# A change to a kernel

A Trainium2 kernel in Tile. Each change is traced through the code before it is run; then its result is given, and at the end why.

## The inputs

From the reference program:

~~~python
D_MODEL = 1024
BATCH = 1
SEQ = 256
DEPTH = 2
N_HEADS = 16
HEAD_DIM = D_MODEL // N_HEADS
Q_BLOCK = 128
MOBA_BLOCK = 256
MOBA_TOPK = 3
N_BUCKETS = 32
MAX_DISTANCE = 128
D_FF = 2816
N_EXPERTS = 8
TOP_K = 2
D_FF_EXPERT = 3584
N_DENSE = (DEPTH + 1) // 2
N_MOE = DEPTH // 2
RMS_EPS = 1e-6
NEG_BIG = -1e30
kernel_name = 'hybrid_stickbreak_moba_moe_block'
_drawn_inputs = setup_inputs
def setup_inputs(seed: int = 0) -> dict:
    key = jax.random.key(seed)
    ks = jax.random.split(key, 14)
    nrm = lambda k, shape, fan_in: jax.random.normal(k, shape, jnp.float32) * fan_in ** -0.5
    x = jax.random.normal(ks[0], (BATCH, SEQ, D_MODEL), jnp.float32)
    w_qkv = nrm(ks[1], (DEPTH, D_MODEL, 3 * D_MODEL), D_MODEL)
    w_o = nrm(ks[2], (DEPTH, D_MODEL, D_MODEL), D_MODEL)
    mixer_norm = 1.0 + 0.02 * jax.random.normal(ks[3], (DEPTH, D_MODEL), jnp.float32)
    ffn_norm = 1.0 + 0.02 * jax.random.normal(ks[4], (DEPTH, D_MODEL), jnp.float32)
    rel_bias = 0.5 * jax.random.normal(ks[5], (N_BUCKETS, N_HEADS), jnp.float32)
    w1 = nrm(ks[6], (N_DENSE, D_MODEL, D_FF), D_MODEL)
    w3 = nrm(ks[7], (N_DENSE, D_MODEL, D_FF), D_MODEL)
    w2 = nrm(ks[8], (N_DENSE, D_FF, D_MODEL), D_FF)
    router = nrm(ks[9], (N_MOE, D_MODEL, N_EXPERTS), D_MODEL)
    e_w1 = nrm(ks[10], (N_MOE, N_EXPERTS, D_MODEL, D_FF_EXPERT), D_MODEL)
    e_w3 = nrm(ks[11], (N_MOE, N_EXPERTS, D_MODEL, D_FF_EXPERT), D_MODEL)
    e_w2 = nrm(ks[12], (N_MOE, N_EXPERTS, D_FF_EXPERT, D_MODEL), D_FF_EXPERT)
    final_norm = 1.0 + 0.02 * jax.random.normal(ks[13], (D_MODEL,), jnp.float32)
    return {'x': x, 'w_qkv': w_qkv, 'w_o': w_o, 'mixer_norm': mixer_norm,
            'ffn_norm': ffn_norm, 'rel_bias': rel_bias, 'w1': w1, 'w3': w3, 'w2': w2,
            'router': router, 'e_w1': e_w1, 'e_w3': e_w3, 'e_w2': e_w2,
            'final_norm': final_norm}
def setup_inputs(seed=0):
    import zlib
    import numpy as np
    out = dict(_drawn_inputs(seed))
    spreads = {}
    factors = {}
    for name, (base, spread) in spreads.items():
        noise = np.random.default_rng([zlib.crc32(name.encode()), seed]).standard_normal(out[name].shape)
        drawn = base * np.exp(spread * noise) if base else spread * noise
        out[name] = __import__('jax').numpy.asarray(drawn.astype(out[name].dtype))
    for name, factor in factors.items():
        out[name] = (out[name] * factor).astype(out[name].dtype)
    return out
~~~

## The kernel

This version passes the check below.

~~~python
import collections
import math
from contextlib import ExitStack
import concourse.bass as bass
import concourse.tile as tile
from concourse import mybir
from concourse.bass import ds
from concourse._compat import with_exitstack
F32 = mybir.dt.float32
F32R = mybir.dt.float32r
BF16 = mybir.dt.bfloat16
AF = mybir.ActivationFunctionType
ALU = mybir.AluOpType
PSUM = bass.MemoryType.PSUM
P = 128
D = 1024
S = 256
NB = S // P
NC = D // P
NH = 16
DH = 64
DFF = 2816
NE = 8
DFE = 3584
FC = 512
EPS = 1e-6
BIG = 1e30
N_BUCKETS = 32
MAX_DISTANCE = 128
RING = 9
RING1, RING2, RING3 = 1, 4, 3
GRAN = 2048
HALF = GRAN // 2
NV = 384
WARM = 6
WARMS = 1, 1, 1
MIDDLE = 6
PUMPS = (7, 7), (7, 7), (7, 7), (7, 7), (2, 3), (2, 3), (1, 3), (2, 2), (2, 2)
@with_exitstack
def block_kernel(ctx: ExitStack, tc: tile.TileContext, x, w_qkv, w_o, mixer_norm, ffn_norm,
                 rel_bias, w1, w3, w2, router, e_w1, e_w3, e_w2, final_norm, onehot, out):
    nc = tc.nc
    nc.scalar.preload_act_table_set("natural_log_exp_and_others")
    const = ctx.enter_context(tc.tile_pool(name="const", bufs=1))
    ring = ctx.enter_context(tc.tile_pool(name="ring", bufs=RING))
    split = ctx.enter_context(tc.tile_pool(name="split", bufs=4))
    act = ctx.enter_context(tc.tile_pool(name="act", bufs=1))
    small = ctx.enter_context(tc.tile_pool(name="small", bufs=2))
    psp = ctx.enter_context(tc.tile_pool(name="psp", bufs=1, space=PSUM))
    dramp = ctx.enter_context(tc.tile_pool(name="dramp", bufs=1, space=bass.MemoryType.DRAM))
    bank = [psp.tile([P, FC], F32, name=f"bank{i}") for i in range(8)]
    jobs = []
    def cols(w, f0, fn, nk=4):
        v = w.rearrange("(c p) f -> p c f", p=P)
        for c in range(0, NC, nk):
            jobs.append((v[:, c:c + nk, f0:f0 + fn], nk, fn))
    def rows(w, f0, fn):
        v = w[f0:f0 + fn].rearrange("(p j) d -> p j d", p=P)
        for j in range(0, fn // P, 2):
            jobs.append((v[:, j:j + 2], 2, D))
    def orows(w, r0, n=FC):
        v = w[r0:r0 + n].rearrange("(c p) d -> p c d", p=P)
        for j in range(0, n // P, 2):
            jobs.append((v[:, j:j + 2], 2, D))
    fcs = [(0, DFF % FC)] + [(f, FC) for f in range(DFF % FC, DFF, FC)]
    ecs = [(f, min(FC, DFE - f)) for f in range(0, DFE, FC)]
    for layer in range(2):
        for g in range(2):
            for part in range(3):
                cols(w_qkv[layer], part * D + g * FC, FC, 2 if (layer, g, part) == (0, 0, 0) else 4)
        for g in range(2):
            orows(w_o[layer], g * 512)
        if layer == 0:
            for i, (f0, fn) in enumerate(fcs):
                cols(w1[0], f0, fn, 4 if fn == FC else 8)
                cols(w3[0], f0, fn, 4 if fn == FC else 8)
                if i:
                    orows(w2[0], *fcs[i - 1])
            orows(w2[0], *fcs[-1])
    prev = None
    for e in range(NE):
        for f0, fn in ecs:
            cols(e_w1[0, e], f0, fn)
            cols(e_w3[0, e], f0, fn)
            if prev is not None:
                rows(e_w2[0, prev[0]], prev[1], prev[2])
            prev = (e, f0, fn)
    tail = e_w2[0, prev[0]][prev[1]:].rearrange("(p j) d -> p j d", p=P)
    jobs.append((tail[:, :, :FC], 4, FC))
    jobs.append((tail[:, :2, FC:], 2, FC))
    jobs.append((tail[:, 2:, FC:], 2, FC))
    def behind(*pairs):
        for a, b in pairs:
            if b is not None:
                tc.add_manual_dep(a.ins, b.ins.name,
                                  mybir.DependencyInfo(mybir.DependencyClass.NoSync,
                                                       mybir.DependencyReason.DATA),
                                  reason="issue order")
    held, recent = [None, None], [None]
    loaded, n_loaded, n_used = [], [0], [0]
    slots_of = collections.deque([ring] * RING)
    def more_ring(name, n, side=None):
        pool = tc.tile_pool(name=name, bufs=n, side=side, reuse_waits="tile")
        slots_of.extendleft([ctx.enter_context(pool)] * n)
        load_ahead()
    def load_next():
        src, nk, fn = jobs[n_loaded[0]]
        pool = slots_of.popleft()
        slots_of.append(pool)
        t = pool.tile([P, GRAN], F32, name="raw")
        nc.sync.dma_start(t[:, :nk * fn].rearrange("p (c f) -> p c f", f=fn), src)
        loaded.append(t)
        n_loaded[0] += 1
    def load_ahead():
        while n_loaded[0] < min(n_used[0] + len(slots_of), len(jobs)):
            load_next()
    def stream(n, g=None, hold=(None, None), free=2):
        got = taken = 0
        while got < n:
            load_ahead()
            t = loaded[n_used[0]]
            _, nk, fn = jobs[n_used[0]]
            n_used[0] += 1
            k = min(nk, HALF // fn)
            for c0 in range(0, nk, k):
                wh = split.tile([P, HALF], F32R, name="wh")
                wl = split.tile([P, HALF], F32R, name="wl")
                m = k * fn
                src = t[:, c0 * fn:c0 * fn + m]
                if g is None:
                    i0 = nc.scalar.activation(wh[:, :m], src, AF.Copy)
                    i1 = nc.vector.tensor_sub(wl[:, :m], src, wh[:, :m].bitcast(F32))
                    if taken >= free:
                        behind((i0, hold[0]), (i1, hold[1]))
                else:
                    for c in range(k):
                        cs = slice(c * fn, (c + 1) * fn)
                        gc = gcol[:, g, got + c0 + c:got + c0 + c + 1]
                        i0 = nc.scalar.activation(wh[:, cs], src[:, cs], AF.Copy, scale=gc)
                        i1 = nc.vector.scalar_tensor_tensor(
                            wl[:, cs], src[:, cs], gc, wh[:, cs].bitcast(F32), op0=ALU.mult,
                            op1=ALU.subtract)
                        if taken >= free:
                            behind((i0, hold[0]), (i1, hold[1]))
                recent[0] = i0
                taken += 1
                for c in range(k):
                    yield wh[:, c * fn:(c + 1) * fn], wl[:, c * fn:(c + 1) * fn]
            got += nk
        assert got == n
    def mm3(ps, s, m, start, stop):
        i0 = nc.tensor.matmul(ps, s[0], m[0], start=start, stop=False)
        nc.tensor.matmul(ps, s[0], m[1], start=False, stop=False)
        i1 = nc.tensor.matmul(ps, s[1], m[0], start=False, stop=stop)
        return i0, i1
    def split_out(src, h, l):
        return (nc.scalar.activation(h, src, AF.Copy),
                nc.vector.tensor_sub(l, src, h.bitcast(F32)))
    ht = [act.tile([P, D], F32, name=f"h{b}") for b in range(NB)]
    op = ctx.enter_context(tc.tile_pool(name="op", bufs=1))
    oh_t, ol_t = (op.tile([P, NC, S], F32R, name=n, bufs=1) for n in ("oh_t", "ol_t"))
    xpool = ExitStack()
    xp = xpool.enter_context(tc.tile_pool(name="xp", bufs=1, side="right"))
    layer0 = ExitStack()
    op0 = layer0.enter_context(tc.tile_pool(name="op0", bufs=2))
    grow = op0.tile([4 * NC, P], F32, name="grow", bufs=1)
    nc.scalar.dma_start(grow[:2 * NC], mixer_norm.rearrange("l (c p) -> (l c) p", p=P))
    nc.scalar.dma_start(grow[2 * NC:], ffn_norm.rearrange("l (c p) -> (l c) p", p=P))
    for b in range(NB):
        for hs in (slice(0, FC), slice(FC, D)):
            nc.sync.dma_start(ht[b][:, hs], x[0, b * P:(b + 1) * P, hs])
        load_next()
    ones = const.tile([P, P], BF16, name="ones")
    nc.vector.memset(ones, 1.0)
    def warm(n, ps, after=None):
        i0 = after
        for _ in range(n):
            i0 = nc.tensor.matmul(ps, ones, ones.unsqueeze(1).to_broadcast([P, 4, P]),
                                  start=True, stop=True)
            behind((i0, after))
        return i0
    warm(WARM, bank[6])
    ident = const.tile([P, P], F32, name="ident")
    nc.gpsimd.memset(ident, 0.0)
    nc.gpsimd.affine_select(out=ident, in_=ident, compare_op=ALU.not_equal, fill=1.0, base=0,
                            pattern=[[-1, P]], channel_multiplier=1)
    warm(4, bank[6], nc.tensor.transpose(bank[7][:, :4 * NC], grow, ident[:4 * NC, :4 * NC]))
    gcol = const.tile([P, 4, NC], F32, name="gcol")
    nc.vector.tensor_copy(gcol.rearrange("p n c -> p (n c)"), bank[7][:, :4 * NC])
    mhalf = const.tile([P, 1], F32, name="mhalf")
    nc.gpsimd.memset(mhalf, -0.5)
    stri = const.tile([P, P], BF16, name="stri")
    nc.gpsimd.memset(stri, 1.0)
    nc.gpsimd.affine_select(out=stri, in_=stri, compare_op=ALU.is_gt, fill=0.0, base=0,
                            pattern=[[1, P]], channel_multiplier=-1)
    iota = const.tile([P, P], BF16, name="iota")
    nc.gpsimd.iota(iota, pattern=[[1, P]], base=1, channel_multiplier=0,
                   allow_small_or_imprecise_dtypes=True)
    before = const.tile([P, NE, NE], BF16, name="before")
    nc.gpsimd.memset(before, 1.0)
    nc.gpsimd.affine_select(out=before, in_=before, compare_op=ALU.is_gt, fill=0.0, base=0,
                            pattern=[[1, NE], [-1, NE]], channel_multiplier=0)
    rv_d = dramp.tile([NH, P, NV], F32, name="rv_d")
    rb = op0.tile([N_BUCKETS, NH], F32, name="rb", bufs=1)
    nc.gpsimd.dma_start(rb, rel_bias)
    oh = op0.tile([N_BUCKETS, S], F32, name="oh", bufs=1)
    nc.gpsimd.dma_start(oh, onehot)
    rv = op0.tile([NH, NV], F32, name="rv", bufs=1)
    nc.gpsimd.memset(rv[:, S:], BIG)
    def bias_rows():
        nc.tensor.matmul(bank[7][:NH, :S], rb, oh, start=True, stop=True)
        nc.vector.tensor_scalar(rv[:, :S], bank[7][:NH, :S], -1.0, None, op0=ALU.mult)
    def bias_tile(pool, h0, n):
        t = pool.tile([P, n, S], F32, name="bias")
        src = bass.AP(tensor=rv_d.tensor, offset=rv_d.offset + h0 * P * NV + P - 1,
                      ap=[[NV - 1, P], [P * NV, n], [1, S]])
        nc.gpsimd.dma_start(t, src)
        return t
    hn = [act.tile([P, D], F32, name=f"hn{b}") for b in range(NB)]
    x_h = xp.tile([P, NB, NC, P], F32R, name="x_h")
    x_l = xp.tile([P, NB, NC, P], F32R, name="x_l")
    xh, xl = ([t[:, b] for b in range(NB)] for t in (x_h, x_l))
    rms = [[const.tile([P, 1], F32, name=f"rms{n}{b}") for b in range(NB)] for n in range(4)]
    def rnorm(b, n):
        ss = small.tile([P, 1], F32, name="ss")
        tmp = sp[1][:, :D] if n == 3 else hn[b]
        i0 = nc.scalar.activation(tmp, ht[b], AF.Square, accum_out=ss)
        ms = small.tile([P, 1], F32, name="ms")
        nc.vector.tensor_scalar(ms, ss, 1.0 / D, EPS, op0=ALU.mult, op1=ALU.add)
        nc.gpsimd.tensor_tensor(rms[n][b], ms, mhalf, op=ALU.pow)
        return i0
    turned_last = [None]
    def turn(b, i):
        ps = bank[3 + 2 * b + i]
        for c in range(4):
            turned_last[0] = nc.tensor.transpose(ps[:, c * P:(c + 1) * P],
                                ht[b][:, (4 * i + c) * P:(4 * i + c + 1) * P], ident)
        return ps
    def norm_t(b, n, rms_too=True):
        for i in range(2):
            i0, i1 = split_out(turn(b, i),
                               xh[b][:, 4 * i:4 * i + 4].rearrange("p c t -> p (c t)"),
                               xl[b][:, 4 * i:4 * i + 4].rearrange("p c t -> p (c t)"))
        if rms_too:
            behind((rnorm(b, n), i0))
        return i0, i1
    def xs(b, c):
        return xh[b][:, c], xl[b][:, c]
    def rms_row(pool, n, ps):
        for b in range(NB):
            nc.tensor.matmul(ps[:, b * P:(b + 1) * P], rms[n][b].to_broadcast([P, P]), ident,
                             start=b == 0, stop=b == NB - 1, skip_group_check=True)
        t = pool.tile([P, S], F32, name="rms_row", bufs=1)
        nc.scalar.activation(t, ps[:, :S], AF.Copy)
        return t
    def turned(ps, c, w):
        for m in range(4):
            to = ps[m // 2].rearrange("p (m b t) -> p m b t", b=NB, t=P)[:, m % 2]
            ms = slice(m * P, (m + 1) * P)
            for i, (a, z) in enumerate(((0, x_h), (0, x_l), (1, x_h))):
                nc.tensor.matmul(to, w[a][:, ms], z[:, :, c], start=c + i + m % 2 == 0,
                                 stop=c == NC - 1 and m % 2 == 1 and i == 2,
                                 skip_group_check=True)
            if m % 2:
                yield
    def attention(layer, hold, bias, early, late, mid, then):
        first, pools = ExitStack(), ExitStack()
        gp = first.enter_context(tc.tile_pool(name=f"gp{layer}", bufs=1, side="right"))
        wp = pools.enter_context(tc.tile_pool(name=f"wp{layer}", bufs=2))
        rs = rms[layer]
        qs = -0.125 if layer else 0.125
        acc = [[bank[0], bank[1]], [bank[2], bank[7]]]
        qT, kT, vv = {}, {}, {}
        if not layer:
            identb = wp.tile([P, P], BF16, name="identb", bufs=1)
            nc.vector.tensor_copy(identb, ident)
            maskb = wp.tile([P, P], BF16, name="maskb", bufs=1)
            nc.gpsimd.memset(maskb, 0.0)
            nc.gpsimd.affine_select(out=maskb, in_=maskb, compare_op=ALU.is_gt, fill=-BIG, base=0,
                                    pattern=[[1, P]], channel_multiplier=-1)
            tri = wp.tile([P, P], F32, name="tri", bufs=1)
            nc.gpsimd.memset(tri, -1.0)
            nc.gpsimd.affine_select(out=tri, in_=tri, compare_op=ALU.is_ge, fill=0.0, base=0,
                                    pattern=[[-1, P]], channel_multiplier=1)
            ntri = wp.tile([P, P], F32R, name="ntri", bufs=1)
            nc.vector.tensor_copy(ntri, tri)
            nones = wp.tile([P, P], F32R, name="nones", bufs=1)
            nc.vector.tensor_scalar(nones, ones, -1.0, None, op0=ALU.mult)
        def project(g, part, banks=(0, 1)):
            if part == 2:
                t = (wp if g else gp).tile([P, NB, FC], F32, name="v", bufs=1)
                vv[g] = t
            else:
                t = (wp if g else gp).tile([P, 4, S], F32, name="qT" if part == 0 else "kT", bufs=1)
                (qT, kT)[part][g] = t
            ps = [bank[i] for i in banks]
            if part < 2 and (g, part) != (0, 0):
                for c, w in enumerate(stream(NC, layer)):
                    yield from turned(ps, c, w)
                for i in range(2):
                    nc.vector.scalar_tensor_tensor(
                        t[:, 2 * i:2 * i + 2], ps[i].rearrange("p (m t) -> p m t", t=S),
                        qs if part == 0 else 1.0,
                        row.unsqueeze(1).to_broadcast([P, 2, S]), op0=ALU.mult, op1=ALU.mult)
                return
            if (g, part) == (0, 0):
                ws = list(stream(NC, layer, hold[0]))
                if not layer:
                    for b in range(NB):
                        behind((rnorm(b, 0), recent[0]))
                for b in range(NB):
                    for c, w in enumerate(ws):
                        mm3(ps[b], xs(b, c), w, c == 0, c == NC - 1)
            else:
                for c, w in enumerate(stream(NC, layer)):
                    for b in range(NB):
                        mm3(ps[b], xs(b, c), w, c == 0, c == NC - 1)
                        yield
            if part == 2:
                nc.scalar.activation(t[:, 0], ps[0], AF.Copy, scale=rs[0])
                nc.vector.tensor_scalar(t[:, 1], ps[1], rs[1], None, op0=ALU.mult)
                return
            nat = [wp.tile([P, FC], F32, name="nat") for _ in range(NB)]
            nc.scalar.activation(nat[0], ps[0], AF.Copy, scale=rs[0])
            nc.vector.tensor_scalar(nat[1], ps[1], rs[1], None, op0=ALU.mult)
            for b in range(NB):
                for i in range(4):
                    nc.tensor.transpose(bank[2][:, i * P:(i + 1) * P],
                                        nat[b][:, i * P:(i + 1) * P], ident)
                nc.vector.tensor_scalar(t[:, :, b * P:(b + 1) * P],
                                        bank[2].rearrange("p (i t) -> p i t", t=P), qs, None,
                                        op0=ALU.mult)
        rot = [0]
        def next_bank(p=0):
            rot[0] += 1
            if layer:
                return bank[(3, 4, 5)[rot[0] % 3]]
            if p < 6:
                return bank[(3, 4, 5, 7)[(rot[0] - 1) % 4]]
            return bank[(3, 4, 5, 3)[(rot[0] - 1) % 4]]
        halves = (0, DH)
        def values(p, ws):
            g, pr = divmod(p, 4)
            ops = bank[6]
            for kb in range(2):
                for o, wT in zip(halves, ws):
                    j0 = pr * P + o
                    nc.tensor.matmul(ops[o:o + DH, kb * P:S], vv[g][:, kb, j0:j0 + DH],
                                     wT[:, kb * S:kb * P + S], start=kb == 0, stop=kb == 1)
            split_out(ops[:, :S], oh_t[:, p], ol_t[:, p])
        def stick(p):
            g, pr = divmod(p, 4)
            zs = [next_bank(p)[:, :3 * P] for _ in halves]
            qk = [(qT[g][o:o + DH, pr], kT[g][o:o + DH, pr]) for o in halves]
            for z, (q, k) in zip(zs, qk):
                nc.tensor.matmul(z[:, :S], k[:, :P], q, start=True, stop=False,
                                 skip_group_check=True)
            for z, (q, k) in zip(zs, qk):
                nc.tensor.matmul(z[:, S:], k[:, P:], q[:, P:], start=False, stop=False,
                                 skip_group_check=True)
            for z in zs:
                nc.tensor.matmul(z[:, :P], identb, maskb, start=False, stop=False,
                                 skip_group_check=True)
                nc.tensor.matmul(z[:, S:], identb, maskb, start=False, stop=True,
                                 skip_group_check=True)
            parts = []
            for z in zs:
                t = wp.tile([P, 3 * P], F32, name="t", bufs=3)
                nc.scalar.activation(t, z, AF.Abs)
                nc.scalar.activation(t, t, AF.Exp, scale=-1.0)
                nc.scalar.activation(t, t, AF.Ln, bias=1.0)
                nc.vector.scalar_tensor_tensor(t, z, 0.0, t, op0=ALU.max, op1=ALU.add)
                sh = wp.tile([P, 3 * P], F32R, name="sh", bufs=3)
                sl = wp.tile([P, 3 * P], F32R, name="sl", bufs=3)
                nc.vector.tensor_copy(sh, t)
                nc.vector.tensor_sub(sl, t, sh.bitcast(F32))
                parts.append((sl, sh))
            yield
            ws = []
            for z, part in zip(zs, parts):
                for i, s in enumerate(part):
                    nc.tensor.matmul(z, ntri, s, start=False, stop=False, skip_group_check=True)
                    nc.tensor.matmul(z[:, P:S], nones, s[:, S:], start=False, stop=i == 1,
                                     skip_group_check=True)
                wT = wp.tile([P, 3 * P], F32, name="wT", bufs=3)
                nc.scalar.activation(wT, z, AF.Exp)
                ws.append(wT)
            yield
            values(p, ws)
        def soft(p):
            g, pr = divmod(p, 4)
            zs = [next_bank()[:, :3 * P] for _ in halves]
            qk = [(qT[g][o:o + DH, pr], kT[g][o:o + DH, pr]) for o in halves]
            bt = bias(wp, p)
            for z, (q, k) in zip(zs, qk):
                nc.tensor.matmul(z[:, :P], q[:, :P], k[:, :P], start=True, stop=False,
                                 skip_group_check=True)
            for z, (q, k) in zip(zs, qk):
                nc.tensor.matmul(z[:, P:], q[:, P:], k, start=False, stop=True,
                                 skip_group_check=True)
            spans = ((slice(0, P), slice(P, S)), (slice(P, 3 * P), slice(0, S)))
            ss = []
            for m, z in enumerate(zs):
                s = wp.tile([P, 3 * P], F32, name="t", bufs=4)
                mn = small.tile([P, 2], F32, name="mn", bufs=4)
                sm = small.tile([P, 2], F32, name="sm", bufs=4)
                rs = small.tile([P, 2], F32, name="rsm", bufs=4)
                for b, (cs, js) in enumerate(spans):
                    nc.vector.tensor_tensor_reduce(
                        out=s[:, cs], in0=z[:, cs], in1=bt[:, m, js], scale=1.0, scalar=3e38,
                        op0=ALU.add, op1=ALU.min, accum_out=mn[:, b:b + 1])
                    nc.scalar.activation(s[:, cs], s[:, cs], AF.Exp, bias=mn[:, b:b + 1],
                                         scale=-1.0, accum_out=sm[:, b:b + 1])
                nc.vector.reciprocal(rs, sm)
                for b, (cs, js) in enumerate(spans):
                    nc.vector.tensor_scalar(s[:, cs], s[:, cs], rs[:, b:b + 1], None, op0=ALU.mult)
                ss.append(s)
            yield
            ws = []
            for s in ss:
                pt = next_bank()[:, :3 * P]
                for i in range(3):
                    nc.tensor.transpose(pt[:, i * P:(i + 1) * P], s[:, i * P:(i + 1) * P], ident)
                wT = wp.tile([P, 3 * P], F32, name="wT", bufs=3)
                nc.scalar.activation(wT, pt, AF.Copy)
                ws.append(wT)
            yield
            values(p, ws)
        def w_out(g):
            def part(b, i, w):
                pr = g * 4 + i
                first = None
                for half in range(2):
                    i0, i1 = mm3(acc[b][half],
                        (oh_t[:, pr, b * P:(b + 1) * P], ol_t[:, pr, b * P:(b + 1) * P]),
                        tuple(a[:, half * FC:(half + 1) * FC] for a in w), pr == 0, pr == NC - 1)
                    first = first or i0
                return first, i1
            if g == 0:
                for i, w in enumerate(stream(4)):
                    for b in range(NB):
                        part(b, i, w)
                        yield
                return
            ws = stream(4)
            for i in range(2):
                w = next(ws)
                for b in range(NB):
                    part(b, i, w)
                    yield
            ws = list(ws)
            for b in range(NB):
                for i in range(2):
                    first, final = part(b, i + 2, ws[i])
                if b:
                    behind((first, b0_last))
                b0_last = final
                for half in range(2):
                    hs = slice(half * FC, (half + 1) * FC)
                    nc.vector.tensor_add(ht[b][:, hs], ht[b][:, hs], acc[b][half])
                then(b)
        def chain(*gens):
            for x in gens:
                yield from x()
        for _ in project(0, 0):
            pass
        row = rms_row(wp, layer, bank[7])
        early()
        for _ in project(0, 1, (5, 6)):
            pass
        fill0 = chain(lambda: project(0, 2), lambda: project(1, 0), lambda: project(1, 1),
                      lambda: project(1, 2))
        fill1 = w_out(0)
        fill2 = w_out(1)
        def pump(f, n):
            for _ in range(n):
                next(f, None)
        head = soft if layer else stick
        running = {}
        np = NH // 2
        for s in range(np + 1):
            f = fill0 if s < 6 else fill1 if s < np else fill2
            if s == 6:
                first.close()
                late()
            if s < np and s != 7:
                running[s] = head(s)
                next(running[s])
            if s == 7 and layer:
                running[s] = head(s)
                next(running[s])
            pump(f, PUMPS[s][0])
            if s:
                next(running[s - 1])
            if s == 7 and not layer:
                running[s] = head(s)
                next(running[s])
            pump(f, PUMPS[s][1])
            if s:
                next(running.pop(s - 1), None)
        pools.close()
        mid()
        for _ in fill2:
            pass
    def gate_mul(t, p1, p3, n, rs=None):
        if rs is None:
            nc.scalar.activation(t[:, :n], p1[:, :n], AF.Silu)
            nc.vector.tensor_mul(t[:, :n], t[:, :n], p3[:, :n])
        else:
            nc.scalar.activation(t[:, :n], p1[:, :n], AF.Silu, scale=rs)
            nc.vector.scalar_tensor_tensor(t[:, :n], p3[:, :n], rs, t[:, :n], op0=ALU.mult,
                                           op1=ALU.mult)
        return t
    def hid_t(t, n, ps, a, c, apart=True):
        k = n // P
        tv = t[:, :n].rearrange("p (f j) -> p j f" if apart else "p (j f) -> p j f", j=k)
        for j in range(k):
            nc.tensor.transpose(ps[:, j * P:(j + 1) * P], tv[:, j], ident)
        split_out(ps[:, :n], a[:, :n], c[:, :n])
        return [(a[:, j * P:(j + 1) * P], c[:, j * P:(j + 1) * P]) for j in range(k)]
    def down(ps, hT, j, w, start, stop):
        for half in range(2):
            mm3(ps[half], hT[j], tuple(a[:, half * FC:(half + 1) * FC] for a in w),
                start and j == 0, stop and j == len(hT) - 1)
    def dense_ffn(pool, hold, then):
        y = [[bank[0], bank[1]], [bank[2], bank[7]]]
        pend = None
        last = len(fcs) - 1
        for i, (f0, n) in enumerate(fcs):
            if i == 0:
                for k in range(2):
                    ws = list(stream(NC, 2, hold[0]) if k == 0 else stream(NC, 2, hold[1], 0))
                    for b in range(NB):
                        for c, w in enumerate(ws):
                            mm3(bank[3 + k + 2 * b][:, :n], xs(b, c), w, c == 0, c == NC - 1)
                row = rms_row(pool, 2, bank[7])
                hid = [gate_mul(pool.tile([P, FC], F32, name="hid"), bank[3 + 2 * b],
                                bank[4 + 2 * b], n, rms[2][b]) for b in range(NB)]
                hT = [hid_t(hid[b], n, y[b][0], pool.tile([P, FC], F32R, name="hth"),
                            pool.tile([P, FC], F32R, name="htl"), False) for b in range(NB)]
            else:
                for k in range(2):
                    for c, w in enumerate(stream(NC, 2)):
                        for _ in turned((bank[3 + 2 * k], bank[4 + 2 * k]), c, w):
                            pass
                rows2 = row.unsqueeze(1).to_broadcast([P, 2, S])
                hT = [[], []]
                for m in range(2):
                    u = [pool.tile([P, FC], F32, name="hid") for _ in range(2)]
                    for k in range(2):
                        nc.vector.tensor_mul(u[k].rearrange("p (m t) -> p m t", t=S),
                                             bank[3 + 2 * k + m].rearrange("p (m t) -> p m t", t=S),
                                             rows2)
                    nc.scalar.activation(u[0], u[0], AF.Silu)
                    nc.vector.tensor_mul(u[1], u[1], u[0])
                    a, z = (pool.tile([P, FC], F32R, name=name) for name in ("hth", "htl"))
                    split_out(u[1], a, z)
                    for j in range(2):
                        for b in range(NB):
                            ts = slice(j * S + b * P, j * S + (b + 1) * P)
                            hT[b].append((a[:, ts], z[:, ts]))
            if pend is not None:
                for j, w in enumerate(stream(len(pend[0]))):
                    for b in range(NB):
                        down(y[b], pend[b], j, w, i == 1, False)
            pend = hT
        ws = list(stream(len(pend[0])))
        for b in range(NB):
            for j, w in enumerate(ws):
                down(y[b], pend[b], j, w, False, True)
            for half in range(2):
                hs = slice(half * FC, (half + 1) * FC)
                nc.vector.tensor_add(ht[b][:, hs], ht[b][:, hs], y[b][half])
            then(b)
    hold = [norm_t(b, 0, False) for b in range(NB)]
    sp = [t.rearrange("p c t -> p (c t)") for t in (oh_t, ol_t)]
    attention(0, hold, None, bias_rows, lambda: None, lambda: None,
              lambda b: hold.append(norm_t(b, 2)))
    hold = hold[2:]
    nc.gpsimd.dma_start(rv_d, rv.unsqueeze(1).to_broadcast([NH, P, NV]))
    layer0.close()
    with tc.tile_pool(name="fp", bufs=4) as fp:
        dense_ffn(fp, hold, lambda b: hold.append(norm_t(b, 1)))
    mp = ctx.enter_context(tc.tile_pool(name="mp", bufs=1))
    rt = mp.tile([P, NC, NE], F32, name="rt")
    nc.gpsimd.dma_start(rt, router[0].rearrange("(c p) e -> p c e", p=P))
    nc.vector.tensor_mul(rt, rt, gcol[:, 3].unsqueeze(2).to_broadcast([P, NC, NE]))
    lg = mp.tile([P, NB, NE], F32, name="lg")
    rank = mp.tile([P, NB, NE], F32, name="rank")
    sel = mp.tile([P, NB, NE], BF16, name="sel")
    slot = mp.tile([P, NB, NE], F32, name="slot")
    raws = [None, None, None]
    def logits(b, after, between=None):
        lps = bank[0][:, b * NE:(b + 1) * NE]
        for c in range(NC):
            if c == MIDDLE and between:
                i0 = between()
                behind((i0, after))
                after = i0
            i0 = nc.tensor.matmul(lps, hn[b][:, c * P:(c + 1) * P], rt[:, c], start=c == 0,
                                  stop=c == NC - 1)
            behind((i0, after))
            after = i0
        return i0, nc.vector.tensor_copy(lg[:, b], lps)
    def ranks(b):
        oth = lg[:, b].unsqueeze(1).to_broadcast([P, NE, NE])
        own = lg[:, b].unsqueeze(2).to_broadcast([P, NE, NE])
        gt = mp.tile([P, NE, NE], BF16, name="gt")
        eq = mp.tile([P, NE, NE], BF16, name="eq")
        nc.vector.tensor_tensor(eq, oth, own, op=ALU.is_equal)
        nc.vector.tensor_mul(eq, eq, before)
        nc.vector.tensor_tensor(gt, oth, own, op=ALU.is_gt)
        nc.vector.tensor_add(gt, gt, eq)
        nc.vector.tensor_reduce(rank[:, b], gt, axis=mybir.AxisListType.X, op=ALU.add)
        return nc.vector.tensor_scalar(sel[:, b], rank[:, b], 2.0, None, op0=ALU.is_lt)
    def numbers(b):
        pps = bank[5 + b][:, :NE]
        if b:
            nc.tensor.matmul(pps, ones, sel[:, 0], start=True, stop=False)
        i0 = nc.tensor.matmul(pps, stri, sel[:, b], start=b == 0, stop=True)
        nc.vector.scalar_tensor_tensor(slot[:, b], pps, 1.0, sel[:, b], op0=ALU.add,
                                       op1=ALU.mult)
        return i0
    def normed(b, half, dve):
        hs = slice(half * FC, (half + 1) * FC)
        if dve:
            return nc.vector.scalar_tensor_tensor(hn[b][:, hs], ht[b][:, hs], rms[3][b],
                                                  gains[half], op0=ALU.mult, op1=ALU.mult)
        i0 = nc.scalar.activation(hn[b][:, hs], ht[b][:, hs], AF.Copy, scale=rms[3][b])
        nc.gpsimd.tensor_mul(hn[b][:, hs], hn[b][:, hs], gains[half])
        return i0
    def route(b):
        for i in range(2):
            ps = turn(b, i)
            xt = hn[b][:, i * FC:(i + 1) * FC]
            if i and b:
                nc.vector.tensor_copy(xt, ps)
            else:
                i0 = nc.scalar.activation(xt, ps, AF.Copy)
        raws[b] = i0
        if not b:
            warm(WARMS[0], bank[1])
            return
        squares = [rnorm(0, 3), rnorm(1, 3)]
        behind((squares[0], raws[1]), (squares[1], squares[0]))
        i0, _ = logits(0, turned_last[0])
        i0 = warm(WARMS[1], bank[7], i0)
        r0 = ranks(0)
        behind((normed(0, 0, True), r0))
        i0, _ = logits(1, i0, lambda: numbers(0))
        i0 = warm(WARMS[2], bank[7], i0)
        i1 = normed(0, 1, False)
        behind((i1, squares[1]))
        i2 = normed(1, 0, False)
        behind((i2, i1))
        r1 = ranks(1)
        behind((normed(1, 1, True), r1))
        held[0] = i2
        raws[2] = i0
    gains, gain_pool = [], ExitStack()
    def load_gains():
        xpool.close()
        more_ring("ring3", RING3, "right")
        rows = gain_pool.enter_context(tc.tile_pool(name="gains", bufs=2, side="right"))
        for half in range(2):
            t = rows.tile([P, FC], F32, name="gain")
            src = ffn_norm[1, half * FC:(half + 1) * FC]
            nc.gpsimd.dma_start(t, src.partition_broadcast(P))
            gains.append(t)
    def bias(pool, p):
        return bias_tile(pool, 2 * p, 2)
    more_ring("ring1", RING1)
    attention(1, hold[2:], bias, lambda: None, load_gains, lambda: more_ring("ring2", RING2), route)
    gain_pool.close()
    ep = ctx.enter_context(tc.tile_pool(name="ep", bufs=1, side="right"))
    eh, el = (sp[0][:, i * D:(i + 1) * D].rearrange("p (c t) -> p c t", t=P) for i in range(2))
    hts = [sp[1][:, i * FC:(i + 1) * FC] for i in range(2)]
    ys = [ep.tile([P, FC], F32R, name="yh"), sp[1][:, D + 2 * S:]]
    pe, pt = (sp[1][:, D + i * S:D + (i + 1) * S].rearrange("p (b t) -> p b t", t=P)
              for i in range(2))
    top = mp.tile([P, 2, NB, NE], F32, name="top")
    tv = mp.tile([P, 2, NB], F32, name="tv")
    isk = mp.tile([P, 2, NB, NE], F32, name="isk")
    ex = mp.tile([P, 3, NB], F32, name="ex")
    gate = mp.tile([P, NB, NE], F32, name="gate")
    def gates():
        for i in range(2):
            behind((nc.vector.tensor_scalar(isk[:, i], rank, float(i), None, op0=ALU.is_equal),
                    held[1]))
            for b in range(NB):
                nc.vector.scalar_tensor_tensor(top[:, i, b], lg[:, b], rms[3][b], isk[:, i, b],
                                               op0=ALU.mult, op1=ALU.mult)
            nc.vector.tensor_reduce(tv[:, i], top[:, i], axis=mybir.AxisListType.X, op=ALU.add)
        nc.vector.tensor_sub(ex[:, 0], tv[:, 1], tv[:, 0])
        nc.scalar.activation(ex[:, 0], ex[:, 0], AF.Exp)
        nc.vector.tensor_scalar(ex[:, 1], ex[:, 0], 1.0, None, op0=ALU.add)
        nc.vector.reciprocal(ex[:, 1], ex[:, 1])
        nc.vector.tensor_mul(ex[:, 2], ex[:, 0], ex[:, 1])
        for b in range(NB):
            nc.vector.tensor_scalar(gate[:, b], isk[:, 0, b], ex[:, 1, b:b + 1], None,
                                    op0=ALU.mult)
            nc.vector.scalar_tensor_tensor(gate[:, b], isk[:, 1, b], ex[:, 2, b:b + 1],
                                           gate[:, b], op0=ALU.mult, op1=ALU.add)
    def gather(e, banks, later):
        def mark(b):
            return nc.vector.tensor_scalar(pe[:, b], iota, slot[:, b, e:e + 1], None,
                                           op0=ALU.is_equal)
        def part(b, i, later):
            ps = bank[banks[i]]
            for c in range(4):
                cc = 4 * i + c
                i0 = nc.tensor.matmul(ps[:, c * P:(c + 1) * P], hn[b][:, cc * P:(cc + 1) * P],
                                      pe[:, b].bitcast(F32), start=b == 0 and c == 0,
                                      stop=b == NB - 1 and c == 3, skip_group_check=True)
                behind((i0, later))
        def done(i):
            split_out(bank[banks[i]], eh[:, 4 * i:4 * i + 4].rearrange("p c t -> p (c t)"),
                      el[:, 4 * i:4 * i + 4].rearrange("p c t -> p (c t)"))
        mark(0)
        if e == 0:
            part(0, 0, later)
            later = numbers(1)
            part(0, 1, later)
            held[1] = mark(1)
            for i in range(2):
                part(1, i, later)
                done(i)
        else:
            mark(1)
            for i in range(2):
                for b in range(NB):
                    part(b, i, later)
                done(i)
    def slots(e):
        ps = bank[2]
        gs = small.tile([P, 1], F32, name="gs")
        for b in range(NB):
            nc.tensor.transpose(ps[:, b * P:(b + 1) * P], pe[:, b].bitcast(F32), ident)
        for b in range(NB):
            nc.tensor.matmul(ps[:, S:S + 1], pe[:, b].bitcast(F32), gate[:, b, e:e + 1],
                             start=b == 0, stop=b == NB - 1, skip_group_check=True)
        nc.scalar.activation(pt.rearrange("p b t -> p (b t)"), ps[:, :S], AF.Copy)
        nc.scalar.activation(gs, ps[:, S:S + 1], AF.Copy)
        return gs
    y = [bank[0], bank[1]]
    def split_y(half, gs, out):
        yh, yl = out
        nc.scalar.activation(yh, y[half], AF.Copy, scale=gs)
        nc.vector.scalar_tensor_tensor(yl, y[half], gs, yh.bitcast(F32), op0=ALU.mult,
                                       op1=ALU.subtract)
        return yh, yl
    def scatter(gs, halves=(0, 1), out=ys):
        n = 0
        for half in halves:
            hs = slice(half * FC, (half + 1) * FC)
            yh, yl = split_y(half, gs, out)
            for b in range(NB):
                ps = bank[7] if n % 2 else bank[2]
                n += 1
                nc.tensor.matmul(ps, pt[:, b], yl, start=True, stop=False)
                i0 = nc.tensor.matmul(ps, pt[:, b], yh, start=False, stop=True)
                i1 = nc.vector.tensor_add(ht[b][:, hs], ht[b][:, hs], ps)
        return i0, i1
    pend, done = None, None
    gather(0, (3, 4), raws[2])
    k = 0
    most_v = None
    pos2 = mp.tile([P, NB, NE], F32, name="pos2")
    for e in range(NE):
        for i, (f0, n) in enumerate(ecs):
            b1, b3 = (5, 6) if k % 2 == 0 else (3, 4)
            k += 1
            for bk in (b1, b3):
                if bk == b3:
                    held[:] = None, None
                for c, w in enumerate(stream(NC, hold=held)):
                    _, last = mm3(bank[bk], (eh[:, c], el[:, c]), w, c == 0, c == NC - 1)
                if pend is not None and bk == b1:
                    hT = hid_t(pend[1], FC, bank[pend[2]], *hts)
            if i == len(ecs) - 1 and e + 1 < NE:
                gather(e + 1, (2, 7), last)
            t = gate_mul(ep.tile([P, FC], F32, name="nat"), bank[b1], bank[b3], n)
            if pend is not None:
                for j, w in enumerate(stream(4)):
                    down(y, hT, j, w, pend[0] == 0, pend[0] == len(ecs) - 1)
            pend = (i, t, b1)
            if i == 0:
                if done is not None:
                    scatter(done)
                else:
                    gates()
                    cps = bank[2]
                    for b in range(NB):
                        nc.tensor.matmul(cps[:, :NE], ones, sel[:, b], start=b == 0,
                                         stop=b == NB - 1)
                    most = mp.tile([P, 1], F32, name="most")
                    nc.vector.tensor_reduce(most, cps[:, :NE], axis=mybir.AxisListType.X,
                                            op=ALU.max)
                    most_i = mp.tile([P, 1], mybir.dt.int32, name="most_i")
                    nc.vector.tensor_copy(most_i, most)
                    nc.vector.tensor_scalar(pos2, slot, -float(P), None, op0=ALU.add)
                done = slots(e)
    hT = hid_t(pend[1], FC, bank[pend[2]], *(sp[0][:, i * FC:(i + 1) * FC] for i in range(2)))
    row = ep.tile([P, FC], F32, name="nat")
    one = sp[0][:, D:D + P]
    nc.gpsimd.tensor_scalar(one, ident, 0.0, 1.0, op0=ALU.mult, op1=ALU.add)
    one = one.bitcast(F32)
    for half in range(2):
        nc.sync.dma_start(row[32 * half:32 * half + 1],
                          final_norm[half * FC:(half + 1) * FC].unsqueeze(0))
    most_v = nc.values_load(most_i[0:1, 0:1], min_val=0, max_val=S)
    def rest(e):
        gs = small.tile([P, 1], F32, name="gs")
        scr = ring.tile([P, GRAN], F32, name="raw")
        scr2 = ring.tile([P, GRAN], F32, name="raw")
        pe = scr2[:, D + S:D + 2 * S].rearrange("p (b t) -> p b t", t=P)
        xe = scr2[:, :D].rearrange("p (c t) -> p c t", t=P)
        pt = scr2[:, D:D + S].rearrange("p (b t) -> p b t", t=P)
        for b in range(NB):
            nc.vector.tensor_scalar(pe[:, b], iota, pos2[:, b, ds(e, 1)], None, op0=ALU.is_equal)
        for b in range(NB):
            nc.tensor.transpose(bank[2][:, b * P:(b + 1) * P], pe[:, b], ident)
        nc.vector.tensor_copy(pt.rearrange("p b t -> p (b t)"), bank[2][:, :S])
        ge = small.tile([P, NB], F32, name="ge")
        nc.vector.tensor_copy(ge, gate[:, :, ds(e, 1)].rearrange("p b o -> p (b o)"))
        for b in range(NB):
            nc.tensor.matmul(bank[7][:, :1], pe[:, b], ge[:, b:b + 1], start=b == 0,
                             stop=b == NB - 1)
        nc.vector.tensor_copy(gs, bank[7][:, :1])
        for i in range(2):
            for c in range(4):
                cc = 4 * i + c
                for b in range(NB):
                    nc.tensor.matmul(bank[3 + i][:, c * P:(c + 1) * P],
                                     hn[b][:, cc * P:(cc + 1) * P], pe[:, b],
                                     start=b == 0 and c == 0, stop=b == NB - 1 and c == 3,
                                     skip_group_check=True)
            nc.vector.tensor_copy(xe[:, 4 * i:4 * i + 4].rearrange("p c t -> p (c t)"),
                                  bank[3 + i])
        for i, (f0, n) in enumerate(ecs):
            for w, ps in ((e_w1, bank[3]), (e_w3, bank[4])):
                wv = w[0][ds(e, 1)].rearrange("o (c p) f -> p (o c) f", p=P)
                for c in range(0, NC, 4):
                    t = ring.tile([P, GRAN], F32, name="raw")
                    tv = t.rearrange("p (c f) -> p c f", f=n)
                    nc.sync.dma_start(tv, wv[:, c:c + 4, f0:f0 + n])
                    for k in range(4):
                        nc.tensor.matmul(ps, xe[:, c + k], tv[:, k], start=c + k == 0,
                                         stop=c + k == NC - 1)
            hid = gate_mul(scr[:, D + FC:], bank[3], bank[4], n)
            hT = scr[:, D:D + FC]
            hv = hid.rearrange("p (f j) -> p j f", j=4)
            for j in range(4):
                nc.tensor.transpose(bank[2][:, j * P:(j + 1) * P], hv[:, j], ident)
            nc.vector.tensor_copy(hT, bank[2])
            wv = e_w2[0][ds(e, 1), f0:f0 + n].rearrange("o (p j) d -> p (o j) d", p=P)
            for j in range(0, 4, 2):
                t = ring.tile([P, GRAN], F32, name="raw")
                tv = t.rearrange("p (c f) -> p c f", f=D)
                nc.sync.dma_start(tv, wv[:, j:j + 2])
                for k in range(2):
                    for half in range(2):
                        nc.tensor.matmul(bank[5 + half], hT[:, (j + k) * P:(j + k + 1) * P],
                                         tv[:, k, half * FC:(half + 1) * FC],
                                         start=i == 0 and j + k == 0,
                                         stop=i == len(ecs) - 1 and j + k == 3)
        yf = scr[:, :D]
        for half in range(2):
            hs = slice(half * FC, (half + 1) * FC)
            nc.vector.tensor_scalar(yf[:, hs], bank[5 + half], gs, None, op0=ALU.mult)
            for b in range(NB):
                nc.tensor.matmul(bank[3 + b], pt[:, b], yf[:, hs], start=True, stop=True)
                nc.vector.tensor_add(ht[b][:, hs], ht[b][:, hs], bank[3 + b])
    with tc.If(most_v > P):
        with tc.For_i(0, NE) as e:
            rest(e)
    ss = small.tile([P, NB, 2], F32, name="ss2")
    for half in range(2):
        hs = slice(half * FC, (half + 1) * FC)
        for j, w in enumerate(stream(4)):
            mm3(y[half], hT[j], w, False, j == 3)
        i0, i1 = scatter(done, (half,), hts if half else ys)
        behind((nc.tensor.matmul(bank[3 + half], one[32 * half:32 * half + 1],
                                 row[32 * half:32 * half + 1], start=True, stop=True), i0))
        for b in range(NB):
            nc.scalar.activation(hn[b][:, hs], ht[b][:, hs], AF.Square,
                                 accum_out=ss[:, b, half:half + 1])
    for b in range(NB):
        behind((nc.vector.tensor_mul(ht[b][:, :FC], ht[b][:, :FC], bank[3]), i1))
        ms = small.tile([P, 1], F32, name="ms")
        nc.vector.tensor_scalar(ms, ss[:, b, 0:1], 1.0 / D, EPS, op0=ALU.mult, op1=ALU.add)
        i1 = nc.vector.scalar_tensor_tensor(ms, ss[:, b, 1:2], 1.0 / D, ms, op0=ALU.mult,
                                            op1=ALU.add)
        rs = small.tile([P, 1], F32, name="rs")
        nc.gpsimd.tensor_tensor(rs, ms, mhalf, op=ALU.pow)
        nc.scalar.activation(hn[b][:, :FC], ht[b][:, :FC], AF.Copy, scale=rs)
        nc.sync.dma_start(out[0, b * P:(b + 1) * P, :FC], hn[b][:, :FC])
        nc.vector.scalar_tensor_tensor(hn[b][:, FC:], ht[b][:, FC:], rs, bank[4],
                                       op0=ALU.mult, op1=ALU.mult)
        nc.sync.dma_start(out[0, b * P:(b + 1) * P, FC:], hn[b][:, FC:])
_INS = ['x', 'w_qkv', 'w_o', 'mixer_norm', 'ffn_norm', 'rel_bias', 'w1', 'w3', 'w2', 'router',
        'e_w1', 'e_w3', 'e_w2', 'final_norm']
_OUTS = [((1, S, D), 'float32')]
def _bucket_onehot():
    import numpy as np
    dist = np.arange(S - 1, -1, -1)
    exact = N_BUCKETS // 2
    nf = np.maximum(dist, 1).astype(np.float32)
    large = exact + (np.log(nf / np.float32(exact)) / np.float32(math.log(MAX_DISTANCE / exact))
                     * np.float32(N_BUCKETS - exact)).astype(np.int32)
    bucket = np.where(dist < exact, dist, np.minimum(large, N_BUCKETS - 1))
    return (np.arange(N_BUCKETS)[:, None] == bucket[None, :]).astype(np.float32)
def kernel(**inputs):
    import numpy as _np
    import concourse.bacc as _bacc
    import concourse.tile as _tile
    from concourse import mybir as _mybir
    from concourse.bass_utils import run_bass_kernel_spmd as _run
    nc = _bacc.Bacc("TRN2", target_bir_lowering=False, num_devices=1)
    arrays, args = {}, []
    given = [(n, _np.ascontiguousarray(inputs[n])) for n in _INS] + [('onehot', _bucket_onehot())]
    for name, a in given:
        arrays[f"in_{name}_dram"] = a
        args.append(nc.dram_tensor(f"in_{name}_dram", a.shape, _mybir.dt.from_np(a.dtype), kind="ExternalInput").ap())
    for i, (shape, dtype) in enumerate(_OUTS):
        dt = _mybir.dt.from_np(_np.dtype(dtype))
        args.append(nc.dram_tensor(f"out_{i}_dram", shape, dt, kind="ExternalOutput").ap())
    with _tile.TileContext(nc, schedule_with_timeline_sim=True) as tc:
        block_kernel(tc, *args)
    r = _run(nc, [arrays], core_ids=[0])
    got = tuple(r.results[0][f"out_{i}_dram"] for i in range(len(_OUTS)))
    return got[0]
~~~

## The check

Each version is built for the chip and then run in the instruction-level simulator with its race detector on. The run must end, and the outputs must be finite and agree with the reference within bounds. A version can fail by a data race, a semaphore race, a deadlock, NaN or inf, wrong values, a read of memory that it has not written, or a refusal by the build. The simulator fills memory that was never written with NaN and refuses most reads of bytes that still belong to an earlier tile. Tile gives a tile its slot at its first write; tiles of one tag take their slots in the order in which the code first writes them, while other ready work may be reordered; a deadlock over slots is found when the kernel is built.

## Change 1, to the kernel above

~~~diff
--- before.py
+++ after.py
@@ -200,20 +200,20 @@
     nc.gpsimd.memset(before, 1.0)
     nc.gpsimd.affine_select(out=before, in_=before, compare_op=ALU.is_gt, fill=0.0, base=0,
                             pattern=[[1, NE], [-1, NE]], channel_multiplier=0)
-    rv_d = dramp.tile([NH, P, NV], F32, name="rv_d")
+    rv_d = dramp.tile([NH, NV], F32, name="rv_d")
     rb = op0.tile([N_BUCKETS, NH], F32, name="rb", bufs=1)
     nc.gpsimd.dma_start(rb, rel_bias)
     oh = op0.tile([N_BUCKETS, S], F32, name="oh", bufs=1)
     nc.gpsimd.dma_start(oh, onehot)
     rv = op0.tile([NH, NV], F32, name="rv", bufs=1)
-    nc.gpsimd.memset(rv[:, S:], BIG)
+    nc.gpsimd.memset(rv[:, :P], BIG)
     def bias_rows():
         nc.tensor.matmul(bank[7][:NH, :S], rb, oh, start=True, stop=True)
-        nc.vector.tensor_scalar(rv[:, :S], bank[7][:NH, :S], -1.0, None, op0=ALU.mult)
+        nc.vector.tensor_scalar(rv[:, P - 1:P - 1 + S], bank[7][:NH, :S], -1.0, None, op0=ALU.mult)
     def bias_tile(pool, h0, n):
         t = pool.tile([P, n, S], F32, name="bias")
-        src = bass.AP(tensor=rv_d.tensor, offset=rv_d.offset + h0 * P * NV + P - 1,
-                      ap=[[NV - 1, P], [P * NV, n], [1, S]])
+        src = bass.AP(tensor=rv_d.tensor, offset=rv_d.offset + h0 * NV,
+                      ap=[[1, P], [NV, n], [1, S]])
         nc.gpsimd.dma_start(t, src)
         return t
     hn = [act.tile([P, D], F32, name=f"hn{b}") for b in range(NB)]
@@ -407,7 +407,7 @@
                 rs = small.tile([P, 2], F32, name="rsm", bufs=4)
                 for b, (cs, js) in enumerate(spans):
                     nc.vector.tensor_tensor_reduce(
-                        out=s[:, cs], in0=z[:, cs], in1=bt[:, m, js], scale=1.0, scalar=3e38,
+                        out=s[:, cs], in0=z[:, cs], in1=bt[:, m, ::-1][:, js], scale=1.0, scalar=3e38,
                         op0=ALU.add, op1=ALU.min, accum_out=mn[:, b:b + 1])
                     nc.scalar.activation(s[:, cs], s[:, cs], AF.Exp, bias=mn[:, b:b + 1],
                                          scale=-1.0, accum_out=sm[:, b:b + 1])
@@ -577,7 +577,7 @@
     attention(0, hold, None, bias_rows, lambda: None, lambda: None,
               lambda b: hold.append(norm_t(b, 2)))
     hold = hold[2:]
-    nc.gpsimd.dma_start(rv_d, rv.unsqueeze(1).to_broadcast([NH, P, NV]))
+    nc.gpsimd.dma_start(rv_d, rv)
     layer0.close()
     with tc.tile_pool(name="fp", bufs=4) as fp:
         dense_ffn(fp, hold, lambda b: hold.append(norm_t(b, 1)))
~~~

### Trace

1. The hunks in order.
 - `rv_d` shrinks from `[NH, P, NV]` to `[NH, NV]`, in DRAM.
 - `rv[:, S:]` filled with BIG becomes `rv[:, :P]` filled with BIG (GpSimd, SBUF tile `rv` of [16, 384]).
 - `bias_rows` writes `rv[:, P - 1:P - 1 + S]` in place of `rv[:, :S]`, from bank 7.
 - `bias_tile` reads `rv_d` at `h0 * NV` with pattern `[[1, P], [NV, n], [1, S]]`.
 - `soft` reads `bt[:, m, ::-1][:, js]` as `in1` of `tensor_tensor_reduce`.
 - The store to `rv_d` becomes `nc.gpsimd.dma_start(rv_d, rv)`, without the broadcast.
 `_bucket_onehot` and the `onehot` argument are not touched.

2. The old values. `dist = np.arange(S - 1, -1, -1)`, so column c of the one-hot stands for distance 255-c. Old `rv[h, c]` was minus the bias at 255-c for c 0..255, and BIG for c 256..383. The old source address is `P-1 + p*(NV-1) + j`, which is row p, column 127-p+j. The distance is therefore 128+p-j. For query block 1 (query 128+p) with `js` 0:256 that is the true distance; for block 0 with `js` 128:256, j = 128+k gives p-k. Both are right, and columns above 255 mask the future. Old coverage of `rv` was 0..255 by the Vector write plus 256..383 by the memset: all 384 columns.

3. Writes to the new `rv`. The memset covers columns 0..127. The Vector write covers P-1 = 127 up to P-1+S = 383 exclusive, so 127..382. Column 127 is written twice; Tile tracks the write-after-write on the tile, and program order puts the memset first, since `bias_rows` is called from `attention(0, ...)` later as `early()`. The union is 0..382. Does any other line write column 383? `rv` is named in the memset, in `bias_rows` and in the store only. The answer is no, on 16 partitions.

4. Who reads column 383? `nc.gpsimd.dma_start(rv_d, rv)` takes the whole tile, columns 0..383, 16 rows of 1536 bytes. So the last 4 bytes of each of 16 rows are read before any write. `rv` is in `op0` with `bufs=1`, and `op0` is opened at the start, before any pool is closed, so those bytes carry no earlier tile's written data either; they hold the simulator's NaN fill. The DMA is a read of memory that was never written, on every schedule.

5. Does that NaN go further? `bias_tile` reads index p+j, at most 127+255 = 382, within head h0+n with step NV. Index 383 is not fetched, so no arithmetic meets it. The failing access is the store itself, and whether the load would be harmless does not undo it.

6. Bounds of the load. The last pair has h0 = 14 and n = 2: offset 14·384 + 127 + 384 + 255 = 15·384 + 382 = 6142, below 16·384 = 6144. Inside. The source rows overlap between partitions (step 1), which a source may do; the destination `t` of [128, 2, 256] names each element once. Its slowest dimension is 128 partitions. The last dimension is contiguous.

7. Values. `t[p, n, j] = rv[p + j]`. The flipped view gives, at key j', `rv[p + 255 - j']`. Masking: an index below 127 means j' > 128+p, which is the future; BIG lands exactly there. For the rest, the index is 127 + (128+p-j'), so column c of the one-hot product is 128+p-j', the true distance d. But column c stands for distance 255-c. So the bias applied is that of 255-d.

8. Could some other line reverse the one-hot? `onehot` is loaded by `nc.gpsimd.dma_start(oh, onehot)` as built, and `matmul(bank[7][:NH, :S], rb, oh, ...)` keeps column order. Nothing reverses it. Check with p = 0, block 0, key 0: j' = 128, index 127, c = 0, distance 255 and bucket 31 instead of bucket 0. With p = 127, block 1, j' = 0: d = 255, c = 255, distance 0 and bucket 0. The masks are right but the bias runs backwards in layer 1's `soft`. `rel_bias` is 0.5 times a normal draw, so logits shift by tenths to over one for nearby keys, and attention weights with them. The result is finite and wrong: a second fault, visible only in the output comparison.

9. Is the reversed operand legal? `in1` starts at element 255 of head m and steps -1, then `js` 128:256 starts at element 127 and steps -1. It stays inside the row, fp32 aligned, partition step unchanged. VectorE access patterns with step -1 are named by the Trainium skill (VectorE performance modes, unit step +1 or -1), so the hardware form exists. `in0` is in PSUM and `in1` in SBUF, so only one PSUM input. Whether the builder's slicing takes `::-1` is not shown in the printed lines.

10. Start alignment of the changed Vector write: column 127 of fp32 is byte 508, a multiple of 4, which fits the SBUF rule. Bank 7 as source is unchanged, with the same neighbours on VectorE.

11. Ordering. The `rv_d` store and the loads in `soft` both go through GpSimd. Queue order does not order a DMA's read after an earlier DMA's write, so the wait must come from Tile. The load's `bass.AP` is on `rv_d.tensor` with `rv_d.offset`, so it names the same DRAM tensor and range as the store, and Tile puts the semaphore between them. The store reads `rv`, so the release of `rv` waits for it. No removed block carried a wait. Space only shrinks, in DRAM.

12. Weighing. Two certain faults. The first met is the store after layer 0, which reads column 383 of `rv`, never written by the memset (0..127) or the Vector write (127..382). The reversed distance comes out only at the final comparison, and would be the outcome if the simulator lets a copied but unused unwritten column through. A refusal of the negative slice is possible but unsupported. The forecast is a failure by a read of unwritten memory, with wrong values behind it.

Verdict before the run: it reads memory that it has not written, or goes out of bounds (chance of passing: 3 in 100).

### Result

The version read memory that it had not written, or went out of bounds.

~~~text
RuntimeError: Attempt to read data for sbuf tensor rv_143 (id: 22) accessed memory that's partially uninitialized
~~~

## Trying a fix

Steps 3 and 4 found it: `rv_143` is tile `rv`, whose column 383 neither write covers, and `nc.gpsimd.dma_start(rv_d, rv)` reads it. The memset must span the tile. Steps 7 and 8 also hold: the one-hot must run by rising distance.

~~~diff
--- before.py
+++ after.py
@@ -207,5 +207,5 @@
     nc.gpsimd.dma_start(oh, onehot)
     rv = op0.tile([NH, NV], F32, name="rv", bufs=1)
-    nc.gpsimd.memset(rv[:, :P], BIG)
+    nc.gpsimd.memset(rv, BIG)
     def bias_rows():
         nc.tensor.matmul(bank[7][:NH, :S], rb, oh, start=True, stop=True)
@@ -904,5 +904,5 @@
 def _bucket_onehot():
     import numpy as np
-    dist = np.arange(S - 1, -1, -1)
+    dist = np.arange(S)
     exact = N_BUCKETS // 2
     nf = np.maximum(dist, 1).astype(np.float32)
~~~

The memset now writes all 384 columns before `bias_rows` overwrites 127 to 382, so the store finds no gap; Tile orders the two writes, which overlapped already. Index 127+d now carries distance d, and lower indices stay BIG. The flipped slice got through the build, so the remaining risk is how its `js` part and step -1 are read in the simulator, where a mistake would give wrong values. Chance of passing: 90 in 100.

The patched version passed the check.

The run confirms that the unwritten read of `rv` is gone and that the outputs agree, though not on a chip. The patch cures both faults and gives up no part of the change; neither hunk was tested alone. "The memset must span the tile" is too strong: storing only columns 0 to 382 would also avoid the read. "The one-hot must run by rising distance" is too: `oh` could be reversed after loading.

## Why change 1 failed

The check's own rule decides the first fault: a `dma_start`'s read of SBUF memory that was never written is refused, whether or not the value is used later. Before the change, the writes to columns 0 to 255 and 256 to 383 met without a gap and together covered the tile.

The second fault falls under the rule that outputs agree with the reference: the order in which the distances stand in `rv` has to match the index by which the load picks a distance. The old pattern fetched column 127 - p + j and matched the falling order. The new index rises with distance, so `dist = np.arange(S)` matches it.

On a chip the unwritten column alone would do no harm: `bias_tile` fetches at most index 127 + 255 = 382 of a head's row, so 383 is copied to `rv_d` and never used. The failing version would still give wrong values on a chip, through the reversed distances (not run).

The trace in hindsight. Steps 3 and 4 decided the message, and steps 7 and 8 the fault behind it. The recounts hold: 6142 is below 6144, byte 508 is 127 times 4, and the reversed view reads index 127 + d, where the failing version holds the bias of 255 - d. Step 9 left the builder's handling of `::-1` open; the failing build reached the simulator with the flipped `in1`, so that slice was accepted, and the patched version's pass bears out its values. Step 11 rests on Tile's tracking through `rv_d.tensor`, and the patched version passed with it.

To carry over. When a change shifts the columns that two writes fill in a tile, add up their union against the whole range that any later instruction or DMA reads; an overlap of one column at one end can leave one column unwritten at the other. When it also turns the direction in which an index runs, check that the table behind the index is turned with it.
